# A change to a kernel

A Trainium2 kernel in Tile for eight cores. Each change is traced through the code before it is run; then its result is given, and at the end why.

## The inputs

From the reference program:

~~~python
D_MODEL = 1024
BATCH = 1
SEQ = 512
DEPTH = 2
GRID_W = 64
CTX_LEN = 256
Q_BLOCK = 128
ROPE_THETA = 10000.0
EPS = 1e-6
N_MOD = 6
N_BRANCH = 3
CONV_DIM = 512
CONV_WIDTH = 31
MLA_HEADS = 8
MLA_Q_RANK = 384
MLA_KV_RANK = 256
MLA_NOPE = 64
MLA_ROPE = 32
MLA_V = 64
MLA_QK = MLA_NOPE + MLA_ROPE
GQA_HEADS = 8
GQA_KV_HEADS = 2
GQA_HEAD_DIM = 64
GQA_GROUP = GQA_HEADS // GQA_KV_HEADS
D_FF = 2816
FFN_CONV_WIDTH = 3
MLA_SCALE = MLA_QK ** -0.5
GQA_SCALE = GQA_HEAD_DIM ** -0.5
SECTION_WIDTHS = (2 * CONV_DIM, MLA_Q_RANK, MLA_KV_RANK, MLA_ROPE,
                  GQA_HEADS * GQA_HEAD_DIM, GQA_KV_HEADS * GQA_HEAD_DIM, GQA_KV_HEADS * GQA_HEAD_DIM,
                  N_BRANCH * D_MODEL)
IN_COLS = 2 * CONV_DIM + MLA_Q_RANK + MLA_KV_RANK + MLA_ROPE + (GQA_HEADS + 2 * GQA_KV_HEADS) * GQA_HEAD_DIM + N_BRANCH * D_MODEL
kernel_name = 'hybrid_conv_mla_gqa_dit_trunk'
~~~

The reference program's inputs, by name, type and shape, before any split over the cores:

~~~text
x: bfloat16 [1, 512, 1024]
c: bfloat16 [1, 1024]
ctx: bfloat16 [1, 256, 1024]
c_ctx: bfloat16 [1024]
w_mod: bfloat16 [2, 1024, 6144]
b_mod: bfloat16 [2, 6144]
g_norm1: bfloat16 [2, 1024]
g_norm2: bfloat16 [2, 1024]
w_in: bfloat16 [2, 1024, 5536]
b_gate: bfloat16 [2, 3072]
conv_dw_w: bfloat16 [2, 31, 512]
conv_dw_b: bfloat16 [2, 512]
conv_ln_g: bfloat16 [2, 512]
conv_ln_b: bfloat16 [2, 512]
w_conv_out: bfloat16 [2, 512, 1024]
g_q_a: bfloat16 [2, 384]
w_q_b: bfloat16 [2, 384, 768]
g_kv_a: bfloat16 [2, 256]
w_kv_b: bfloat16 [2, 256, 1024]
g_mla_q: bfloat16 [2, 96]
g_mla_k: bfloat16 [2, 96]
w_mla_o: bfloat16 [2, 512, 1024]
g_gqa_q: bfloat16 [2, 64]
g_gqa_k: bfloat16 [2, 64]
w_gqa_o: bfloat16 [2, 512, 1024]
w_out: bfloat16 [2, 1024, 1024]
w_up: bfloat16 [2, 1024, 5632]
ffn_dw_w: bfloat16 [2, 3, 5632]
ffn_dw_b: bfloat16 [2, 5632]
w_down: bfloat16 [2, 2816, 1024]
~~~

## The kernel

This version passes the check below. Parts that the changes do not touch are left out, as marked.

~~~python
import ml_dtypes
import numpy as np
import concourse.bass as bass
from concourse import mybir
AF = mybir.ActivationFunctionType
ALU = mybir.AluOpType
AX = mybir.AxisListType
BF = mybir.dt.bfloat16
F32 = mybir.dt.float32
F16 = mybir.dt.float16
FR = mybir.dt.float32r
EIGHT = ("core_a", "core_b", "hbm")
EPS = 1e-6
FB = (128, 128, 96)
def input_shard_spec():
    last3 = (None, None, EIGHT)
    last2 = (None, EIGHT)
    return {
        "x": last3, "ctx": last3,
        "g_norm1": last2, "g_norm2": last2,
        "conv_dw_w": last3, "conv_dw_b": last2, "conv_ln_g": last2, "conv_ln_b": last2,
        "w_conv_out": last3,
        "w_mla_o": last3, "w_gqa_o": last3, "w_out": last3,
        "w_down": (None, EIGHT, None),
    }
def rope_tables(rot, rows, cols):
    nf = rot // 4
    inv = 1.0 / (10000.0 ** (np.arange(nf, dtype=np.float32) / nf))
    ar, ac = rows[:, None] * inv, cols[:, None] * inv
    ang = np.concatenate([ar, ar, ac, ac], axis=-1)
    return np.cos(ang).T, np.sin(ang).T
def build_consts():
# ... lines 33 to 37 left out
    cols = np.tile(np.arange(64), 8).astype(np.float32)
# ... lines 39 to 49 left out
    def __init__(self, i):
        self.i, self.name = i, "cab"[i]
        self.cond = 1 if i == 0 else 0
        self.sl = slice(256 * i, 256 * i + 256)
class Wide:
    def __init__(self, name, a, e):
        self.name, self.n, self.sl = name, e - a, slice(a, e)
        self.o = 0 if name == "c" else 2
        self.nb, self.nh = self.n // 128, self.n // 2
def kernel(tc, ins, outs):
    from contextlib import ExitStack
    with ExitStack() as es:
        K(tc, ins, outs, es).run()
class K:
# ... lines 64 to 74 left out
        self.C, self.X = Wide("c", 0, 256), Wide("x", 256, 768)
# ... lines 76 to 79 left out
    def big(self, dtype=F32):
        return self.pb.tile([128, 512], F32, name="big", tag="big")
    def small(self, dtype=F32, cols=512):
        return self.pb.tile([128, cols], dtype, name="sml", tag="big")
    def dst(self, name, shape, dtype=F16):
        if name not in self.dsts:
            self.dsts[name] = self.ex.tile(shape, dtype, name=name)
        return self.dsts[name]
    def gather(self, out, in_, pat, rearr=False, sizes=None):
        cc = self.cc
        sem = cc.sems[self.nsem]
        self.nsem += 1
        kw = {"rearrange": pat, "sizes": sizes} if rearr else {"repeat": pat}
        inc = cc.remote_dma_broadcast_einops(out, in_, remote_sem=sem, **kw)
        cc.wait_inc(sem, inc, acquire=[out])
    def rsq(self, out, ssq, scale, n, P=128):
        nc = self.nc
        v = self.wk2.tile([128, 32], F32, name="rsqv")
        nc.vector.tensor_scalar(v[0:P, 0:n], ssq, scale, EPS, ALU.mult, ALU.add)
        nc.gpsimd.tensor_tensor(out, v[0:P, 0:n], self.nhalf[0:P, 0:n], ALU.pow)
    def setup(self):
# ... lines 101 to 104 left out
        self.wrm = const.tile([128, 128], BF, name="wrm")
        nc.gpsimd.memset(self.wrm[:], 0.0)
        self.ones32 = const.tile([128, 1], F32, name="ones32")
        nc.vector.memset(self.ones32[:], 1.0)
        self.nhalf = const.tile([128, 32], F32, name="nhalf")
        nc.vector.memset(self.nhalf[:], -0.5)
        self.ones = const.tile([128, 1], BF, name="ones")
        nc.vector.memset(self.ones[:], 1.0)
        thw = const.tile([128, 1], F32, name="thw")
        nc.scalar.activation(thw[:], self.ones32[:], AF.Tanh)
        self.c1 = const.tile([128, 194], BF, name="c1")
# ... lines 116 to 118 left out
        self.p2 = const.tile([128, 112], F32, name="p2")
        nc.gpsimd.memset(self.p2[:], 0.0)
        s1 = const.tile([16, 128], BF, name="s1")
        s1b = const.tile([16, 128], BF, name="s1b")
        xin = self.wk.tile([128, 6, 128], BF, name="xin")
# ... lines 124 to 133 left out
        self.W = {}
        self.setup0()
        self.p1 = const.tile([128, 16], F32, name="p1")
        self.xT = const.tile([128, 768], F32, name="xT")
# ... lines 138 to 140 left out
        sq = self.wkb.tile([128, 512], BF, name="sq", tag="wb")
        sqc = self.wkb.tile([128, 512], BF, name="sq", tag="wb")
# ... lines 143 to 146 left out
        pc = const.tile([128, 16], F32, name="pcond")
        nc.vector.tensor_copy(pc[:], pt[:, 0:16])
        pc = pc[:]
        th = const.tile([128, 16], F32, name="thc")
        nc.scalar.activation(th[:], pc, AF.Tanh, scale=0.5)
        self.stats("st", [(sqc, 2), (sq, 4)])
        sc = const.tile([128, 16], F32, name="scf")
        nc.vector.scalar_tensor_tensor(sc[:], th[:], 1.0, pc, ALU.add, ALU.mult)
        self.sc = const.tile([128, 8, 2, 2], BF, name="sc")
# ... lines 156 to 163 left out
        nc.scalar.copy(self.p1[:], pt[:, 0:16])
    def warm(self, n, k=4):
        ps = self.big()
        r = self.wrm
        for _ in range(n):
            self.nc.tensor.matmul(ps[:, 0:128 * k], r[:], r[:].unsqueeze(1).to_broadcast([128, k, 128]), start=True, stop=True)
    def idents(self):
        nc, const = self.nc, self.const
        self.identr = const.tile([128, 128], FR, name="identr")
        nc.vector.tensor_copy(self.identr[:], self.ident)
        self.identh = const.tile([128, 128], F16, name="identh")
        nc.vector.tensor_copy(self.identh[:], self.ident)
    def idents2(self):
        nc, const = self.nc, self.const
        self.sel = const.tile([128, 2], F16, name="sel")
        nc.vector.tensor_copy(self.sel[:], self.c1[:, 128:130])
        self.identf = const.tile([128, 128], F32, name="identf")
        nc.vector.tensor_copy(self.identf[:], self.ident)
        self.negid = const.tile([128, 128], BF, name="negid")
        nc.gpsimd.tensor_scalar(self.negid[:], self.ident, -1.0, None, ALU.mult)
        for br, P in (("m", 97), ("g", 65)):
            nc.scalar.copy(self.dsts["qk" + br][P - 1:P, 1, :], self.ones32[P - 1:P, :].to_broadcast([1, 768]))
    def load_wmod0(self, b0, b1, tag):
        t = self.wp.tile([128, b1 - b0, 8, 128], BF, name=f"w_mod0{b0}", tag=tag)
        if b0:
            self.hold(t)
        src = self.ins["w_mod"][0].rearrange("(k p) (j c) -> p j k c", p=128, j=6)
        for j in range(b0, b1):
            self.wmod[j] = t[:, j - b0]
            self.nc.sync.dma_start(out=t[:, j - b0], in_=src[:, j, :, bass.ds(self.pid * 128, 128)])
    def load_wmod(self):
        w = self.wmod_1 = self.wp.tile([128, 8, 768], BF, name="w_mod", tag="modup")
        self.hold(w)
        src = self.ins["w_mod"][1].rearrange("(k p) c -> p k c", p=128)
        for k in range(0, 8, 2):
            self.nc.sync.dma_start(out=w[:, k:k + 2, :], in_=src[:, k:k + 2, bass.ds(self.pid * 768, 768)])
    def hold(self, tile):
        ap = tile[:]
        while len(ap.shape) > 2:
            ap = ap[:, 0]
        self.nc.gpsimd.memset(ap[0:1, 0:1], 0.0)
    def param_loads(self):
        nc, ins, const, pid = self.nc, self.ins, self.const, self.pid
        ld = nc.sync.dma_start
        self.s2 = s2 = const.tile([12, 128], BF, name="s2")
        nc.gpsimd.memset(s2[:], 0.0)
        self.s4 = const.tile([16, 352], BF, name="s4")
        self.s2a = const.tile([10, 128], BF, name="s2a")
        self.s3 = s3 = const.tile([32, 128], BF, name="s3")
        nc.gpsimd.memset(s3[:], 0.0)
        self.gr = gr = const.tile([1, 2, 320], BF, name="grow")
        self.own = const.tile([96, 192], F32, name="own")
# ... lines 216 to 229 left out
    def setup2(self):
# ... lines 231 to 233 left out
        for i, M in enumerate(FB):
            nc.tensor.transpose(pt[0:M, 16 + 16 * i:32 + 16 * i], self.s4[:, 128 * i:128 * i + M], self.ident[0:16, 0:16])
        nc.tensor.transpose(pt[:, 80:112], self.s3[:, :], self.ident[0:32, 0:32])
        self.p2h = const.tile([128, 112], F32, name="p2h")
# ... lines 238 to 243 left out
    def setup1(self):
# ... lines 245 to 247 left out
        self.p2a = const.tile([128, 10], F32, name="p2a")
        nc.scalar.copy(self.p2a[:], pt[:, 0:10])
        self.gb = const.tile([96, 2, 320], F32, name="gb")
        on = const.tile([1, 96], BF, name="onerow")
# ... lines 252 to 256 left out
    def setup0(self):
        nc, const = self.nc, self.const
        for br in "mg":
            nc.gpsimd.memset(self.dsts["v" + br][:], 1.0)
        self.y2 = {}
        for S in (self.C, self.X):
            y = const.tile([128, S.n + 32], F16, name="y2" + S.name)
            nc.gpsimd.memset(y[:], 0.0)
            self.y2[S.name] = y
    def P(self, l, nm, i=0, half=False, P=128):
        c = {"bg": 3 * l + i, "dwb": 6 + l, "lng": 8 + l, "lnb": 10 + l, "fw": 16 + 16 * (i // 12) + i % 12 + 6 * l, "fb": 28 + 16 * (i // 4) + i % 4 + 2 * l}[nm]
        t = self.p2h if half else self.p2
        return t[0:P, c:c + 1]
    def mod_tiles(self, l):
        if l not in self.mod:
            self.mod[l] = (self.const.tile([128, 6, 2], F32, name=f"mod{l}"), self.const.tile([128, 2, 2], F32, name=f"modA{l}"),
                           self.const.tile([128, 2], F32, name=f"g1h{l}"))
        return self.mod[l]
    def mod_derive(self, l, b0, b1):
        nc = self.nc
        m, A, g1h = self.mod[l]
        for i, (j, g) in enumerate(((1, 12), (4, 14))):
            if b0 <= j < b1:
                nc.vector.tensor_scalar(A[:, i, :], m[:, j, :], 1.0, self.p1[:, g + l:g + l + 1], ALU.add, ALU.mult)
        if b1 > 2:
            nc.vector.tensor_scalar(g1h[:], m[:, 2, :], 0.5, None, ALU.mult)
    def mods0(self, b0, b1):
        nc = self.nc
        ps = self.small()
        for b in range(b0, b1):
            for k in range(8):
                nc.tensor.matmul(ps[:, 4 * b:4 * b + 4], self.wmod[b][:, k, :], self.sc[:, k].rearrange("p a s -> p (a s)"), start=(k == 0 and b == b0), stop=(k == 7 and b == b1 - 1))
        m, A, g1h = self.mod_tiles(0)
        pv = ps[:, 0:24].rearrange("p (b a s) -> p b a s", a=2, s=2)
        mb = m[:, b0:b1]
        nc.vector.tensor_tensor(mb, pv[:, b0:b1, 0, :], self.p1[:, b0:b1].unsqueeze(2).to_broadcast([128, b1 - b0, 2]), ALU.add)
        nc.vector.tensor_tensor(mb, pv[:, b0:b1, 1, :], mb, ALU.add)
        self.mod_derive(0, b0, b1)
    def mods(self):
        nc = self.nc
        w = self.wmod_1
        ps = self.small()
        for k in range(8):
            for b in range(6):
                nc.tensor.matmul(ps[:, 4 * b:4 * b + 4], w[:, k, 128 * b:128 * b + 128], self.sc[:, k].rearrange("p a s -> p (a s)"), start=(k == 0 and b == 0), stop=(k == 7 and b == 5))
        pay = self.wk.tile([128, 6, 2], F32, name="modpay")
        pv = ps[:, 0:24].rearrange("p (b a s) -> p b a s", a=2, s=2)
        nc.vector.tensor_tensor(pay[:], pv[:, :, 0, :], self.p1[:, 6:12].unsqueeze(2).to_broadcast([128, 6, 2]), ALU.add)
        nc.vector.tensor_tensor(pay[:], pv[:, :, 1, :], pay[:], ALU.add)
        self.gather(self.dsts["modall"][:], pay[:].rearrange("p b s -> p (b s)"), "R p f -> S p R f")
    def mods_own(self):
        nc = self.nc
        m, _, _ = self.mod_tiles(1)
        vpid = nc.vector.partition_id()
        view = self.dsts["modall"][:].rearrange("p r f -> p (r f)").rearrange("p (j r s) -> p j r s", r=8, s=2)
        nc.vector.tensor_copy(m[:].unsqueeze(2), view[:, :, bass.ds(vpid, 1), :])
        self.mod_derive(1, 0, 6)
    def wtile(self, name, shape, hold=True, tag=None):
        t = self.W[name] = self.wp.tile(shape, BF, name=name, tag=tag or name)
        if hold:
            self.hold(t)
        return t
    def win(self, l):
        return self.ins["w_in"][l].rearrange("(k p) c -> p k c", p=128)
    SECS = (("kva", 384, 288), ("qa", 0, 384), ("gk", 1184, 256), ("gq", 672, 512))
    def weights_a0(self, l=0, hold=False, secs=(0, 1)):
        if 0 in secs:
            self.wlat = {}
        for i in secs:
            nm, c0, w = self.SECS[i]
            t = self.wlat[nm] = self.wtile("w_" + nm, [128, 8, w], hold)
            for k in ((0, 4) if w < 512 else (0, 2, 4, 6)):
                e = k + (4 if w < 512 else 2)
                self.nc.sync.dma_start(out=t[:, k:e, :], in_=self.win(l)[:, k:e, 1024 + c0:1024 + c0 + w])
            if l == 0 and nm == "qa":
                for _ in range(7):
                    next(self.plg)
    def weights_a1(self, l, hold):
        nc, ins = self.nc, self.ins
        wkvb = self.wtile("w_kvb", [128, 2, 1024], hold)
        nc.sync.dma_start(out=wkvb[:], in_=ins["w_kv_b"][l].rearrange("(k p) c -> p k c", p=128))
        wqb = self.wtile("w_qb", [128, 3, 768], hold)
        nc.sync.dma_start(out=wqb[:], in_=ins["w_q_b"][l].rearrange("(k p) c -> p k c", p=128))
    def weights_b(self, l, hold):
        nc, pid = self.nc, self.pid
        glu = self.wtile("w_glu", [128, 8, 128], hold)
        for h in range(2):
            nc.sync.dma_start(out=glu[:, :, 64 * h:64 * h + 64], in_=self.win(l)[:, :, bass.ds(pid * 64 + 512 * h, 64)])
    def weights_c(self, l):
        nc, ins, pid = self.nc, self.ins, self.pid
        g = self.wtile("w_gate", [128, 8, 384])
        for b in range(3):
            nc.sync.dma_start(out=g[:, :, 128 * b:128 * b + 128], in_=self.win(l)[:, :, bass.ds(pid * 128 + 2464 + 1024 * b, 128)])
    def weights_c2(self, l):
        nc, ins = self.nc, self.ins
        wc = self.wtile("w_co", [128, 8, 128])
        for h in range(2):
            nc.sync.dma_start(out=wc[64 * h:64 * h + 64], in_=ins["w_conv_out"][l].rearrange("(k p) c -> p k c", p=64))
        wo = self.wtile("w_o", [128, 8, 128])
        nc.sync.dma_start(out=wo[0:64], in_=ins["w_mla_o"][l].rearrange("(k p) c -> p k c", p=64))
        nc.sync.dma_start(out=wo[64:128], in_=ins["w_gqa_o"][l].rearrange("(k p) c -> p k c", p=64))
        wout = self.wtile("w_out", [128, 8, 128])
        nc.sync.dma_start(out=wout[:], in_=ins["w_out"][l].rearrange("(k p) c -> p k c", p=128))
    def weights_d0(self, l):
        nc, ins = self.nc, self.ins
        dn = self.wtile("w_dn", [128, 3, 1024])
        for i in range(3):
            nc.sync.dma_start(out=dn[0:FB[i], i, :], in_=ins["w_down"][l, 128 * i:128 * i + FB[i], :])
    def weights_d(self, l):
        nc, ins, pid = self.nc, self.ins, self.pid
        up = self.wtile("w_up", [128, 8, 2, 352], True, "modup")
        src = ins["w_up"][l].rearrange("(k p) c -> p k c", p=128)
        for k in range(0, 8, 4):
            for h in range(2):
                nc.sync.dma_start(out=up[:, k:k + 4, h, :], in_=src[:, k:k + 4, bass.ds(pid * 352 + 2816 * h, 352)])
    def diags(self, l):
        diag = self.W["diag"] = self.wp.tile([128, 16, 64], BF, name="diag")
        for t, n, c in ((0, 15, 80 + 15 * l), (15, 1, 110 + l)):
            self.nc.vector.tensor_tensor(diag[:, t:t + n], self.c1[:, 130:194].unsqueeze(1).to_broadcast([128, n, 64]),
                                         self.p2h[:, c:c + n].unsqueeze(2).to_broadcast([128, n, 64]), ALU.mult)
    def square(self, sl, eng):
        sq = self.wkb.tile([128, 512], BF, name="sq", tag="wb")
        n = sl.stop - sl.start
        xs = self.xT[:, sl]
        if eng == "act":
            self.nc.scalar.activation(sq[:, 0:n], xs, AF.Square)
        else:
            self.nc.vector.tensor_tensor(sq[:, 0:n], xs, xs, ALU.mult)
        return sq
    def stats(self, name, sqs):
        nc = self.nc
        nb = sum(b for _, b in sqs)
        ps = self.small()
        c = 0
        for sq, k in sqs:
            for b in range(k):
                nc.tensor.matmul(ps[:, c:c + 1], sq[:, 128 * b:128 * b + 128], self.ones[:], start=True, stop=True)
                c += 1
        pay = self.wk2.tile([128, 8], F32, name="stpay")
        nc.vector.tensor_copy(pay[:, 0:nb], ps[:, 0:nb])
        self.gather(self.dsts[name][:], pay[:, 0:nb], "R p f -> S p R f")
    def norm_r(self, name, nb):
        nc = self.nc
        ssq = self.wk2.tile([128, 8], F32, name="ssq")
        nc.vector.tensor_reduce(ssq[:, 0:nb], self.dsts[name][:].rearrange("p r b -> p b r"), AX.X, ALU.add)
        v = self.wk2.tile([128, 8], F32, name="rsv")
        nc.vector.tensor_scalar(v[:, 0:nb], ssq[:, 0:nb], 1.0 / 1024, EPS, ALU.mult, ALU.add)
        rb = self.wk2.tile([128, 8], FR, name="rbn", bufs=3)
        nc.gpsimd.tensor_tensor(rb[:, 0:nb], v[:, 0:nb], self.nhalf[:, 0:nb], ALU.pow)
        return rb
    def norm_bc(self, rb, b0):
        nc = self.nc
        bc = self.big()
        for b in range(2):
            nc.tensor.matmul(bc[:, 128 * b:128 * b + 128], rb[:, b0 + b:b0 + b + 1].to_broadcast([128, 128]), self.identr[:], start=True, stop=True)
        return bc
    def norm1(self, l, S, bc):
        nc = self.nc
        m, A, _ = self.mod[l]
        t = self.wkf.tile([128, 512], F32, name="nt", tag="wf")
        nc.vector.scalar_tensor_tensor(t[:, 0:256], self.xT[:, S.sl], A[:, 0, S.cond:S.cond + 1], bc[:, 0:256], ALU.mult, ALU.mult)
        bias = m[:, 0, S.cond:S.cond + 1]
        hv = self.hpay[:, :, :, 32 * S.i:32 * S.i + 32]
        tv = t[:, 0:256].rearrange("p (s c) -> p s c", s=8)
        nc.scalar.activation(hv[:, :, 0, :], tv, AF.Identity, bias=bias)
        return lambda: nc.vector.scalar_tensor_tensor(hv[:, :, 1, :], tv, bias, hv[:, :, 0, :], ALU.add, ALU.subtract)
    def send_h1(self, l, mid=None):
        self.gather(self.dsts["ht"][:], self.hpay[:], "R p S i c -> S p R i c", True)
        if mid:
            mid()
        for i in range(l, 3):
            self.gather(self.dsts["e1"][:, :, 256 * i:256 * i + 256], self.hpay[:, :, 0, 32 * i:32 * i + 32], "R p a c -> S p R (a c)")
    def norm2(self, l, S, bc):
        nc = self.nc
        t = self.wkf.tile([128, 512], F32, name="nt", tag="wf")
        m, A, _ = self.mod[l]
        nc.vector.scalar_tensor_tensor(t[:, 0:256], self.xT[:, S.sl], A[:, 1, S.cond:S.cond + 1], bc[:, 0:256], ALU.mult, ALU.mult)
        h = self.wk.tile([128, 256], F16, name="hown" + S.name)
        nc.scalar.activation(h[:], t[:, 0:256], AF.Identity, bias=m[:, 3, S.cond:S.cond + 1])
        return h
    def send_h2(self, S, h, parts=((0, 256),)):
        for a, e in parts:
            self.gather(self.dsts["e2"][:, :, S.sl.start + a:S.sl.start + e], h[:, a:e], "R p c -> S p R c")
    def rope_gains(self, l):
        nc = self.nc
        self.tab = {}
        for nm, g0, nope, rot, c0 in (("mq", 0, 64, 32, 0), ("mk", 96, 64, 32, 0), ("gq", 192, 0, 64, 64), ("gk", 256, 0, 64, 64)):
            d = nope + rot
            g = self.gb[:, l, g0:g0 + d]
            C = self.wk.tile([96, d], F32, name="tc" + nm)
# ... lines 447 to 449 left out
            Sn = self.wk.tile([96, rot], F32, name="ts" + nm)
# ... lines 451 to 456 left out
    def rope(self, out, src, nm, nh, nope, tab=None):
# ... lines 458 to 462 left out
        sw = self.wkf.tile([96, 512], F32, name="sw", tag="wf")
# ... lines 464 to 470 left out
    def qkv(self, l):
        nc, W = self.nc, self.W
        ht = self.dsts["ht"]
        T = 96
        def sec(nm):
            w = self.wlat[nm]
            wd = w.shape[2]
            ps = self.big()
            for k in range(8):
                ni = 1 if nm == "gq" else 2
                for i in range(ni):
                    wi = 128 if nm == "gk" and i else wd
                    nc.tensor.matmul(ps[0:T, 0:wi], ht[:, k, i, :], w[:, k, 0:wi], start=(k == 0 and i == 0), stop=(k == 7 and i == ni - 1))
            return ps
        ms = self.wk.tile([T, 32], F32, name="ms")
        rs = self.wk.tile([T, 32], F32, name="rs")
        ep = self.wk.tile([T, 32], F32, name="ep")
        new = lambda nm, dt=F32, w=512: self.wkf.tile([T, w], dt, name=nm, tag="wf")
        def rsqrt(a, b):
            nc.vector.tensor_scalar(ep[:, a:b], ms[:, a:b], EPS, None, ALU.add)
            nc.gpsimd.tensor_tensor(rs[:, a:b], ep[:, a:b], self.nhalf[0:T, a:b], ALU.pow)
        def bc(ap, h, d):
            return ap.unsqueeze(2).to_broadcast([T, h, d])
        def tr(src, h, d, ps, c):
            nc.tensor.matmul(ps[0:d, c * T:c * T + T], src[:, h, :], self.identr[0:T, 0:T], start=True, stop=True)
# ... lines 496 to 505 left out
        la = self.wk.tile([T, 640], F32, name="latn")
        nc.scalar.activation(la[:, 0:384], pqa[0:T, 0:384], AF.Identity, scale=rs[:, 0:1])
        nc.vector.tensor_scalar(la[:, 384:640], pkva[0:T, 0:256], rs[:, 1:2], None, ALU.mult)
        kr = self.wk.tile([T, 32], F32, name="krt")
# ... lines 510 to 512 left out
        vp = self.wk.tile([T, 8, 64], F16, name="vpay", tag="vpay", bufs=2)
# ... lines 514 to 518 left out
        tk = self.wk.tile([T, 2, 64], F32, name="tgk")
# ... lines 520 to 526 left out
        lh = self.wk.tile([128, 5, T], F16, name="lath")
# ... lines 528 to 547 left out
        trk = self.wk.tile([T, 2, 64], FR, name="trgk")
# ... lines 549 to 556 left out
        vp = self.wk.tile([T, 8, 64], F16, name="vpay", tag="vpay", bufs=2)
# ... lines 558 to 560 left out
        for c, s_ in sqs:
            nc.vector.tensor_reduce(ms[:, c:c + 4], s_, AX.X, ALU.add)
        yield "up"
        gp = self.wk.tile([64, 8, 2, T], FR, name="gpay", tag="xp", bufs=2)
        ps = self.big()
# ... lines 566 to 585 left out
        rsqrt(4, 12)
        yield "gqa"
        tm = []
        for b in range(2):
# ... lines 590 to 599 left out
        for b in range(2):
            o = heads(new("trmq", FR)[:, 0:384], 96)
            nc.vector.tensor_tensor(o, tm[b], bc(rs[:, 4 + 4 * b:8 + 4 * b], 4, 96), ALU.mult)
            trm.append(o)
        yield "mla"
        mp = self.wk.tile([96, 8, 2, T], FR, name="mlapay", tag="xp", bufs=2)
        for i, src in ((1, trm2), (0, trm)):
# ... lines 607 to 613 left out
    def att_max(self, S, br, b):
        nc = self.nc
        P = 96 if br == "m" else 64
# ... lines 617 to 619 left out
        if b == 0:
            self.nm[S.i, br] = self.wk2.tile([128, 2], BF, name="nm", bufs=6)
        nm = self.nm[S.i, br]
        mx = self.wk2.tile([128, 2], F32, name="mx")
        for j, (a, e) in enumerate(parts):
            ps = self.big()
            nc.tensor.matmul(ps[:, 0:e - a], qk[0:P, 0, q0 + 128 * b:q0 + 128 * b + 128], qk[0:P, 1, a:e], start=True, stop=True)
            nc.vector.reduce_max(nm[:, b:b + 1] if S.cond else mx[:, j:j + 1], ps[:, 0:e - a], axis=AX.X)
        if not S.cond:
            nc.vector.tensor_tensor(nm[:, b:b + 1], mx[:, 0:1], mx[:, 1:2], ALU.max)
    def att_row(self, S, br, eng):
        nc = self.nc
        nm = self.nm[S.i, br]
        P = 96 if br == "m" else 64
        pm = self.small()
        for b in range(2):
            nc.tensor.matmul(pm[P:P + 1, 128 * b:128 * b + 128], nm[:, b:b + 1], self.negid[:], start=True, stop=True, tile_position=(0, P))
        (nc.scalar.copy if eng == "act" else nc.vector.tensor_copy)(self.dsts["qk" + br][P:P + 1, 0, S.sl], pm[P:P + 1, 0:256])
    def att_steps(self, S, br, queue, lead, done):
# ... lines 639 to 643 left out
        def pv(b, p):
            for q in range(2):
                nc.tensor.matmul(po[:, 65 * q:65 * q + 65], p[:, 128 * q:128 * q + 128], va[:, b, 0:65], start=(b == 0 and q == 0), stop=(b == nch - 1 and q == 1))
            if b == nch - 1:
                done(self.att_norm(po))
        for b in range(nch):
            ps = self.big()
            nc.tensor.matmul(ps[:, 0:256], qk[:, 1, 128 * b:128 * b + 128], qk[:, 0, S.sl], start=True, stop=True)
            p = self.wkb.tile([128, 512], BF, name="p", tag="wb")
# ... lines 653 to 657 left out
    def attention(self, items, lead=3, lag=3):
        queue, late, n, fill = [], [], 0, []
        def tick(force=False):
            while late and (force or late[0][0] <= n):
                late.pop(0)[1]()
        for it in items:
            if callable(it):
                it()
                continue
            if isinstance(it, list):
                while fill:
                    fill.pop(0)()
                fill = it
                continue
            S, br, act = it
            for _ in self.att_steps(S, br, queue, lead, lambda o, act=act: late.append((n + (lag if br == "m" else 9), lambda: act(o)))):
                n += 1
                tick()
                if fill:
                    fill.pop(0)()
        while queue:
            queue.pop(0)()
        return lambda: tick(True)
    def att_norm(self, po):
        nc = self.nc
        ov = po[:, 0:130].rearrange("p (q d) -> p q d", d=65)
        rc = self.wk2.tile([128, 2, 1], F32, name="rc")
        nc.vector.reciprocal(rc[:], ov[:, :, 64:65])
        o = self.wk2.tile([128, 2, 64], F16, name="onorm", bufs=3)
        nc.vector.tensor_tensor(o[:], ov[:, :, 0:64], rc[:].to_broadcast([128, 2, 64]), ALU.mult)
        return o
    def att_out(self, S, br, o, opay):
        nc = self.nc
        o0 = 0 if br == "m" else 64
        pt = self.small(F16, 1024)
        for q in range(2):
            nc.tensor.transpose(pt[o0:o0 + 64, 128 * q:128 * q + 128], o[:, q, :], self.identh[:])
        nc.scalar.copy(opay[o0:o0 + 64, :].rearrange("p (r b t) -> p b r t", r=8, t=16),
                       pt[o0:o0 + 64, 0:256].rearrange("p (b r t) -> p b r t", r=8, t=16))
    def proj(self, ps, w, c0, M, h, n):
        for k in range(8):
            self.nc.tensor.matmul(ps[0:M, 0:n], w[:, k, c0:c0 + M], h[:, k, :], start=(k == 0), stop=(k == 7))
    def conv_glu(self, l, S):
        nc, W = self.nc, self.W
        n, nh = S.n, S.nh
        ps = self.big()
        self.proj(ps, W["w_glu"], 0, 128, self.dsts["e1"][:, :, S.sl], n)
        th = self.wkb.tile([64, 512], F16, name="gth", tag="wb")
        nc.scalar.activation(th[:, 0:n], ps[64:128, 0:n], AF.Tanh, scale=0.5)
        y = self.y2[S.name]
        nc.vector.scalar_tensor_tensor(y[0:64, 15:15 + n], th[:, 0:n], 1.0, ps[0:64, 0:n], ALU.add, ALU.mult)
        nc.vector.tensor_copy(y[64:128, 14:14 + n], y[0:64, 15:15 + n])
    def conv_taps(self, l, S):
        nc, W = self.nc, self.W
        n, nh = S.n, S.nh
        y = self.y2[S.name]
        pc = self.big()
        for t in range(16):
            for hf in range(2):
                nc.tensor.matmul(pc[64 * hf:64 * hf + 64, 0:nh], W["diag"][:, t, :], y[:, 2 * t + nh * hf:2 * t + nh * hf + nh], start=(t == 0), stop=(t == 15))
        yb = self.wk.tile([128, nh], F16, name="yb" + S.name)
        sq = self.wk2.tile([128, 256], BF, name="ysq")
        nc.scalar.activation(yb[:], pc[:, 0:nh], AF.Identity, bias=self.P(l, "dwb"))
        nc.scalar.activation(sq[:, 0:nh], pc[:, 0:nh], AF.Square, bias=self.P(l, "dwb"))
        return yb, sq
    def conv_sums(self, S, yb, sq):
        nc = self.nc
        nh = S.nh
        hb = nh // 128
        st = self.small()
        hb = nh // 128
        for i, (t, sel) in enumerate(((yb, self.sel), (sq, self.selb))):
            for b in range(hb):
                c = i * S.nb + 2 * b
                nc.tensor.matmul(st[:, c:c + 2], t[:, 128 * b:128 * b + 128], sel, start=True, stop=True)
        nc.vector.tensor_copy(self.lnpay[:, :, S.o:S.o + S.nb], st[:, 0:2 * S.nb].rearrange("p (i b) -> p i b", i=2))
        if S.o:
            self.gather(self.dsts["ln"][:], self.lnpay[:].rearrange("p i b -> p (i b)"), "R p f -> S p R f")
    def conv_r(self):
        nc = self.nc
        s = self.wk2.tile([128, 2, 6], F32, name="lns")
        nc.vector.tensor_reduce(s[:].rearrange("p i b -> p (i b)"), self.dsts["ln"][:].rearrange("p r b -> p b r"), AX.X, ALU.add)
        d = nc.vector
        v = self.wk2.tile([128, 4, 6], F32, name="lnv4")
# ... lines 742 to 748 left out
    def conv_r2(self, s, r):
        d = self.nc.vector
        rb = self.wk2.tile([128, 2, 6], F16, name="lnrb")
        d.tensor_copy(rb[:, 0], r)
        d.scalar_tensor_tensor(rb[:, 1], r, -1.0, s[:, 0], ALU.mult, ALU.mult)
        return rb
    def conv_b(self, l, S, yb, rb):
# ... lines 756 to 764 left out
        t = self.wkf.tile([128, 512], F32, name="lnt", tag="wf")
        nc.vector.tensor_tensor(t[:, 0:nh], yb[:], bc[:, 0:nh], ALU.mult)
        nc.vector.tensor_tensor(t[:, 0:nh], t[:, 0:nh], bc[:, nh:2 * nh], ALU.add)
        v = self.wkf.tile([128, 512], F32, name="lnv", tag="wf")
        nc.gpsimd.tensor_scalar(v[:, 0:nh], t[:, 0:nh], self.P(l, "lng", half=True), self.P(l, "lnb", half=True), ALU.mult, ALU.add)
        return v
    def conv_c(self, l, S, v):
        nc = self.nc
        nh = S.nh
        th = self.wkf.tile([128, 512], F32, name="lnth", tag="wf")
        nc.scalar.activation(th[:, 0:nh], v[:, 0:nh], AF.Tanh)
        ypay = self.wk.tile([128, nh], F16, name="ypay" + S.name)
        nc.vector.scalar_tensor_tensor(ypay[:], th[:, 0:nh], 1.0, v[:, 0:nh], ALU.add, ALU.mult)
        ya = self.dst("y" + S.name, [128, 8, nh])
        self.gather(ya[:], ypay[:], "R p c -> S p R c")
    def gate_tile(self, S):
        return self.wk.tile([128, 3, S.n], F16, name="gate" + S.name, tag="gate" + S.name)
    def gates(self, l, S, T, blocks=(0, 1, 2)):
        nc = self.nc
        n = S.n
        for b in blocks:
            ps = self.big()
            self.proj(ps, self.W["w_gate"], 128 * b, 128, self.dsts["e1"][:, :, S.sl], n)
            nc.scalar.activation(T[:, b, :], ps[:, 0:n], AF.Tanh, scale=0.5, bias=self.P(l, "bg", b, True))
    def merge_a(self, l, S, T, mid=None):
        nc, W = self.nc, self.W
# ... lines 791 to 793 left out
        for k in range(8):
# ... lines 795 to 797 left out
            if mid and k == 3:
                self.warm(1)
                mid()
        u = self.wk.tile([128, n], F16, name="mu0" + S.name)
# ... lines 802 to 804 left out
    def merge(self, l, S, T, u0):
        nc, W = self.nc, self.W
        oa = self.dsts["e2"]
        u = [self.wkb.tile([128, 512], F16, name=f"mu{i}", tag="wb") for i in range(2)]
        po = [self.big(), self.big()]
        for k in range(8):
            for i in range(2):
                sl = slice(64 * i, 64 * i + 64)
                nc.tensor.matmul(po[i][:, 0:256], W["w_o"][sl, k, :], oa[sl, k, S.sl], start=(k == 0), stop=(k == 7))
        for i in range(2):
            nc.vector.scalar_tensor_tensor(u[i][:, 0:256], T[:, 1 + i, :], 1.0, po[i][:, 0:256], ALU.add, ALU.mult)
            if i == 0:
                nc.vector.tensor_tensor(u[0][:, 0:256], u[0][:, 0:256], u0, ALU.add)
        mp = self.wk2.tile([128, 256], F16, name="mpay")
        nc.vector.tensor_tensor(mp[:], u[0][:, 0:256], u[1][:, 0:256], ALU.add)
        self.gather(self.dsts["e1"][:, :, S.sl], mp[:], "R p c -> S p R c")
    def outproj(self, l, S):
        nc = self.nc
        ps = self.big()
        self.proj(ps, self.W["w_out"], 0, 128, self.dsts["e1"][:, :, S.sl], 256)
        xt = self.xT[:, S.sl]
        nc.vector.scalar_tensor_tensor(xt, ps[:, 0:256], self.mod[l][2][:, S.cond:S.cond + 1], xt, ALU.mult, ALU.add)
    def ffn_up(self, l, S, mid=None):
        nc, up = self.nc, self.W["w_up"]
        h = self.dsts["e2"]
        a, e = {0: (0, 256), 1: (256, 513), 2: (511, 768)}[S.i]
        n, o = e - a, S.sl.start - a
        lo, hi = 1 - o, min(256, n - o - 1)
        F = self.wk2.tile([128, 3, 256], F16, name="F", bufs=3)
        for i, M in enumerate(FB):
            pss, cs = [], []
            for hf in (1, 0):
                ps = self.big()
                for k in range(8):
                    nc.tensor.matmul(ps[0:M, 0:n], up[:, k, hf, 128 * i:128 * i + M], h[:, k, a:e], start=(k == 0), stop=(k == 7))
                half = hf == 1
                w = [self.P(l, "fw", 12 * i + 2 * t + hf, half, M) for t in range(3)]
                c = self.wkf.tile([128, 256], F32, name=f"cv{hf}", tag="wf")
                nc.scalar.activation(c[0:M, :], ps[0:M, o:o + 256], AF.Identity, scale=w[1], bias=self.P(l, "fb", 4 * i + hf, half, M))
                pss.append((ps, w))
                cs.append(c)
                if mid and i == 0 and hf:
                    mid()
            for (ps, w), c in zip(pss, cs):
                nc.vector.scalar_tensor_tensor(c[0:M, lo:256], ps[0:M, lo + o - 1:o + 255], w[0], c[0:M, lo:256], ALU.mult, ALU.add)
            for (ps, w), c in zip(pss, cs):
                nc.vector.scalar_tensor_tensor(c[0:M, 0:hi], ps[0:M, o + 1:o + 1 + hi], w[2], c[0:M, 0:hi], ALU.mult, ALU.add)
            self.ffn_gate()
            self.pend = (F, i, M, cs)
        return F
    def ffn_gate(self):
        nc = self.nc
        if self.pend is None:
            return
        F, i, M, (g, a) = self.pend
        self.pend = None
        th = self.wkb.tile([128, 512], F16, name="fth", tag="wb")
        nc.scalar.activation(th[0:M, 0:256], g[0:M, :], AF.Tanh)
        nc.vector.scalar_tensor_tensor(g[0:M, :], th[0:M, 0:256], 1.0, g[0:M, :], ALU.add, ALU.mult)
        nc.gpsimd.tensor_tensor(F[0:M, i, :], g[0:M, :], a[0:M, :], ALU.mult)
    def ffn_down(self, l, S, F):
        nc, dn = self.nc, self.W["w_dn"]
        rp = self.wk.tile([128, 8, 256], F16, name="rspay", tag="xp", bufs=2)
        for j in range(0, 8, 2):
            ps = self.big()
            for jj in range(2):
                for i, M in enumerate(FB):
                    nc.tensor.matmul(ps[:, 256 * jj:256 * jj + 256], dn[0:M, i, 128 * (j + jj):128 * (j + jj) + 128], F[0:M, i, :], start=(i == 0), stop=(i == 2))
            sv = ps[:].rearrange("p (j c) -> p j c", j=2)
            if j % 4:
                nc.vector.tensor_copy(rp[:, j:j + 2, :], sv)
            else:
                nc.scalar.copy(rp[:, j:j + 2, :], sv)
        self.gather(self.dsts["e1"][:, :, S.sl], rp[:], "R p S c -> S p R c", True)
    def ffn_res(self, l, S, out=None):
        nc = self.nc
        ra = self.dsts["e1"]
        ps = self.big()
        for k in range(8):
            nc.tensor.matmul(ps[:, 0:256], self.identh[:], ra[:, k, S.sl], start=(k == 0), stop=(k == 7))
        xt = self.xT[:, S.sl]
        nc.vector.scalar_tensor_tensor(xt if out is None else out, ps[:, 0:256], self.mod[l][0][:, 5, S.cond:S.cond + 1], xt, ALU.mult, ALU.add)
    def declare(self):
        self.dst("modall", [128, 8, 12], F32)
        self.dst("ht", [128, 8, 2, 96])
        self.dst("qkm", [97, 2, 768], FR)
        self.dst("qkg", [65, 2, 768], FR)
        self.dst("vm", [128, 6, 66])
        self.dst("vg", [128, 6, 66])
        self.dst("e1", [128, 8, 768])
        self.dst("e2", [128, 8, 768])
        self.dst("st", [128, 8, 6], F32)
        for S in self.S:
            self.dst("st" + S.name, [128, 8, 2], F32)
        for W in (self.C, self.X):
            self.dst("y" + W.name, [128, 8, W.nh])
        self.hpay = self.wk.tile([128, 8, 2, 96], F16, name="hpay")
        self.dst("ln", [128, 8, 12], F32)
        self.lnpay = self.wk.tile([128, 2, 6], F32, name="lnpay")
        self.mod = {}
        self.pend = None
    def run(self):
        tc, nc = self.tc, self.nc
        self.declare()
        with tc.collective(replica_groups=[list(range(8))], shared_outs=[t[:] for t in self.dsts.values()], sems=56) as cc:
            self.cc = cc
            ms = tc.manual_schedule()
            ms.__enter__()
            self.setup()
            for l in range(2):
                self.layer(l)
            flat = self.dsts["e2"].bitcast(BF)[:].rearrange("p r c -> p (r c)") if False else self.dsts["e2"][:].rearrange("p r c -> p (r c)").bitcast(BF)
            oas = []
            for S in self.S[1:]:
                xb = self.wkb.tile([128, 512], BF, name="xb", tag="wb")
                self.ffn_res(1, S, xb[:, 0:256])
                pt = self.small(BF, 1024)
                for b in range(2):
                    nc.tensor.transpose(pt[:, 128 * b:128 * b + 128], xb[:, 128 * b:128 * b + 128], self.ident)
                op = self.wk2.tile([128, 2, 128], BF, name="op")
                nc.vector.tensor_copy(op[:], pt[:, 0:256].rearrange("p (b c) -> p b c", c=128))
                oa = flat[:, 2048 * (S.i - 1):2048 * S.i].rearrange("p (b c) -> p b c", b=2)
                self.gather(oa, op[:], "R p b c -> S p b (R c)")
                oas.append(oa)
            nc.gpsimd.tensor_copy(oas[0][0:1, 0, 0:1], oas[0][0:1, 0, 0:1])
            ms.__exit__(None, None, None)
        ov = self.outs[0][0].rearrange("(h b p) c -> h p b c", h=2, p=128)
        for h, oa in enumerate(oas):
            (nc.sync, nc.scalar)[h].dma_start(out=ov[h], in_=oa)
    def until(self, gen, mark):
        for m in gen:
            if m == mark:
                break
    def layer(self, l):
        C, X = self.C, self.X
        c, a, b = self.S
        SS = self.S[l:]
        if l == 0:
            self.plg = self.param_loads()
            next(self.plg)
            self.idents()
            self.weights_a0(0, True)
            self.mods0(0, 2)
            rb = self.norm_r("st", 6)
            bcs = [self.norm_bc(rb, 2 * i) for i in range(3)]
            los = [self.norm1(0, S, bcs[S.i]) for S in SS]
            for lo in los:
                lo()
            self.warm(11)
            self.send_h1(0, lambda: self.weights_a0(0, True, (2, 3)))
            self.idents2()
            self.weights_a1(0, True)
            self.weights_b(0, True)
            for _ in self.plg:
                pass
        else:
            rb, los = {}, {}
            def res(S):
                self.ffn_res(0, S)
                return self.square(S.sl, "act")
            sc = res(c)
            sa = res(a)
            self.stats("stc", [(sc, 2)])
            self.stats("sta", [(sa, 2)])
            sb = res(b)
            rc = self.norm_r("stc", 2)
            self.stats("stb", [(sb, 2)])
            self.warm(1)
            ra = self.norm_r("sta", 2)
            lo = [self.norm1(1, c, self.norm_bc(rc, 0)), self.norm1(1, a, self.norm_bc(ra, 0))]
            rb = self.norm_r("stb", 2)
            self.warm(4)
            lo[0]()
            lo[1]()
            self.norm1(1, b, self.norm_bc(rb, 0))()
            self.warm(10)
            self.send_h1(1)
        self.weights_c(l)
        q = self.qkv(l)
        self.until(q, "kva")
        if l == 0:
            self.setup1()
        self.rope_gains(l)
        if l:
            self.diags(l)
        T = {W.name: self.gate_tile(W) for W in ((C, X) if l == 0 else (X,))}
        yb, u = {}, {}
        self.until(q, "lat")
        if l == 0:
            self.until(q, "up")
            self.conv_glu(l, C)
            self.setup2()
            self.until(q, "gqa")
            self.load_wmod()
            self.until(q, "mla")
            self.conv_glu(l, X)
            self.gates(l, X, T["x"], (0, 1))
            self.until(q, None)
            self.diags(l)
        else:
            self.gates(l, X, T["x"], (0,))
            self.until(q, "up")
            self.conv_glu(l, X)
            self.until(q, "gqa")
            self.warm(3)
            yb["x"] = self.conv_taps(l, X)
            self.until(q, "mla")
            self.gates(l, X, T["x"], (1,))
            self.conv_sums(X, *yb["x"])
            self.warm(3)
            self.until(q, None)
        self.weights_c2(l)
        op = {S.i: self.wk.tile([128, 256], F16, name="opay" + S.name) for S in SS}
        self.nm, cv = {}, {}
        W2 = (C, X) if l == 0 else (X,)
        def conv_r():
            cv["r"] = self.conv_r()
        def conv_b():
            rc = self.conv_r2(*cv["r"])
            for W in W2:
                cv[W.name] = self.conv_b(l, W, yb[W.name][0], rc)
        def conv_c():
            for W in W2:
                self.conv_c(l, W, cv[W.name])
        def mx(S, br, *bs):
            return lambda: [self.att_max(S, br, b) for b in bs or (0, 1)]
        def row(S, br):
            return lambda: self.att_row(S, br, "act")
        def gate(W, *blocks):
            return lambda: self.gates(l, W, T[W.name], blocks)
        def G(S):
            return S, "g", lambda o: self.att_out(S, "g", o, op[S.i])
        def M(S):
            def f(o):
                self.att_out(S, "m", o, op[S.i])
                self.gather(self.dsts["e2"][:, :, S.sl], op[S.i][:], "R p c -> S p R c")
            return S, "m", f
        def loads():
            self.weights_d0(l)
            self.weights_d(l)
        def nop():
            pass
        def both(*fs):
            return lambda: [f() for f in fs]
        def w1():
            self.warm(1, 2)
        if l == 0:
            def taps(W):
                def f():
                    yb[W.name] = self.conv_taps(l, W)
                return f
            def sums():
                self.conv_sums(C, *yb["c"])
                self.conv_sums(X, *yb["x"])
            def load0():
                self.load_wmod0(2, 5, "w_dn")
                self.load_wmod0(5, 6, "mod05")
            def mods1():
                self.mods()
                self.weights_d(l)
            def mods0():
                self.mods0(2, 6)
            rest = self.attention([
                mx(c, "g"), mx(a, "g"), gate(X, 2), row(c, "g"), taps(C), row(a, "g"), taps(X),
                [mx(b, "g", 0), mx(b, "g", 1), both(sums, load0), mx(c, "m"), row(b, "g"), gate(C, 0), mods1, both(mx(a, "m", 0), conv_r),
                 mx(a, "m", 1), gate(C, 1), both(mx(b, "m", 0), row(c, "m")), mx(b, "m", 1), w1, gate(C, 2)],
                G(c), G(a), G(b), [row(a, "m"), conv_b, w1, w1, nop, conv_c, row(b, "m"), w1, mods0, w1, w1, w1], M(c), M(a), M(b)])
        else:
            loads()
            rest = self.attention([
                mx(a, "g"), mx(b, "g"), gate(X, 2), row(a, "g"), row(b, "g"),
                [conv_r, mx(a, "m", 0), w1, mx(a, "m", 1), w1, conv_b, mx(b, "m", 0), w1, row(a, "m"), mx(b, "m", 1), conv_c, w1],
                G(a), G(b), [nop, w1, nop, row(b, "m")], M(a), M(b)])
        def merge(S):
            W = C if S.cond else X
            x0 = S.sl.start - W.sl.start
            self.merge(l, S, T[W.name][:, :, x0:x0 + 256], u[W.name][:, x0:x0 + 256])
        def outp(S):
            self.outproj(l, S)
            return self.square(S.sl, "act")
        def stat(S, sq):
            self.stats("st" + S.name, [(sq, 2)])
        def norms2(*SS):
            for S in SS:
                rr[S.i] = self.norm_r("st" + S.name, 2)
        def h2(S):
            return self.norm2(l, S, self.norm_bc(rr[S.i], 0))
        rr = {}
        F = {}
        if l == 0:
            u["c"] = self.merge_a(l, C, T["c"], rest)
            merge(c)
            u["x"] = self.merge_a(l, X, T["x"])
            merge(a)
            merge(b)
            sc = outp(c)
            self.warm(2)
            stat(c, sc)
            self.warm(1)
            sa = outp(a)
            self.warm(2)
            stat(a, sa)
            norms2(c)
            sb = outp(b)
            self.warm(2)
            hc = h2(c)
            stat(b, sb)
            self.send_h2(c, hc)
            norms2(a)
            self.warm(1)
            ha = h2(a)
            norms2(b)
            self.send_h2(a, ha)
            self.warm(4)
            def last():
                self.send_h2(b, h2(b))
                self.mods_own()
            F[0] = self.ffn_up(l, c, last)
            self.weights_d0(l)
            self.weights_a0(1, True, (0, 1, 2, 3))
            self.weights_a1(1, True)
            self.weights_b(1, True)
            F[1] = self.ffn_up(l, a)
            self.ffn_down(l, c, F[0])
            F[2] = self.ffn_up(l, b)
            self.ffn_gate()
            self.ffn_down(l, a, F[1])
            self.ffn_down(l, b, F[2])
        else:
            u["x"] = self.merge_a(l, X, T["x"], rest)
            merge(a)
            merge(b)
            self.warm(2)
            sa = outp(a)
            self.warm(2)
            sb = outp(b)
            stat(a, sa)
            self.warm(2)
            norms2(a)
            stat(b, sb)
            self.warm(2)
            norms2(b)
            ha = h2(a)
            self.send_h2(a, ha)
            self.send_h2(b, h2(b), ((0, 2), (2, 256)))
            self.warm(7)
            F[1] = self.ffn_up(l, a)
            F[2] = self.ffn_up(l, b)
            self.ffn_gate()
            self.ffn_down(l, a, F[1])
            self.ffn_down(l, b, F[2])
~~~

## The check

Each version is built for the chip and then run in the instruction-level simulator with its race detector on. The run must end, and the outputs must be finite and agree with the reference within bounds. A version can fail by a data race, a semaphore race, a deadlock, NaN or inf, wrong values, a read of memory that it has not written, or a refusal by the build. The simulator fills memory that was never written with NaN and refuses most reads of bytes that still belong to an earlier tile. Tile gives a tile its slot at its first write; tiles of one tag take their slots in the order in which the code first writes them, while other ready work may be reordered; a deadlock over slots is found when the kernel is built.

## Change 1, to the kernel above

~~~diff
--- before.py
+++ after.py
@@ -1002,18 +1002,17 @@
             self.until(q, None)
             self.diags(l)
         else:
+            self.warm(2)
+            self.until(q, "up")
             self.gates(l, X, T["x"], (0,))
-            self.until(q, "up")
+            self.until(q, "gqa")
+            self.until(q, "mla")
             self.conv_glu(l, X)
-            self.until(q, "gqa")
-            self.warm(3)
-            yb["x"] = self.conv_taps(l, X)
-            self.until(q, "mla")
             self.gates(l, X, T["x"], (1,))
-            self.conv_sums(X, *yb["x"])
-            self.warm(3)
+            self.warm(2)
             self.until(q, None)
-        self.weights_c2(l)
+        if l == 0:
+            self.weights_c2(l)
         op = {S.i: self.wk.tile([128, 256], F16, name="opay" + S.name) for S in SS}
         self.nm, cv = {}, {}
         W2 = (C, X) if l == 0 else (X,)
@@ -1039,20 +1038,17 @@
                 self.att_out(S, "m", o, op[S.i])
                 self.gather(self.dsts["e2"][:, :, S.sl], op[S.i][:], "R p c -> S p R c")
             return S, "m", f
-        def loads():
-            self.weights_d0(l)
-            self.weights_d(l)
         def nop():
             pass
+        def taps(W):
+            def f():
+                yb[W.name] = self.conv_taps(l, W)
+            return f
         def both(*fs):
             return lambda: [f() for f in fs]
         def w1():
             self.warm(1, 2)
         if l == 0:
-            def taps(W):
-                def f():
-                    yb[W.name] = self.conv_taps(l, W)
-                return f
             def sums():
                 self.conv_sums(C, *yb["c"])
                 self.conv_sums(X, *yb["x"])
@@ -1070,11 +1066,14 @@
                  mx(a, "m", 1), gate(C, 1), both(mx(b, "m", 0), row(c, "m")), mx(b, "m", 1), w1, gate(C, 2)],
                 G(c), G(a), G(b), [row(a, "m"), conv_b, w1, w1, nop, conv_c, row(b, "m"), w1, mods0, w1, w1, w1], M(c), M(a), M(b)])
         else:
-            loads()
+            def sums():
+                self.conv_sums(X, *yb["x"])
+                self.weights_c2(l)
+                self.weights_d(l)
             rest = self.attention([
-                mx(a, "g"), mx(b, "g"), gate(X, 2), row(a, "g"), row(b, "g"),
-                [conv_r, mx(a, "m", 0), w1, mx(a, "m", 1), w1, conv_b, mx(b, "m", 0), w1, row(a, "m"), mx(b, "m", 1), conv_c, w1],
-                G(a), G(b), [nop, w1, nop, row(b, "m")], M(a), M(b)])
+                mx(a, "g"), gate(X, 2), row(a, "g"), taps(X),
+                [mx(b, "g", 0), mx(b, "g", 1), sums, row(b, "g"), mx(a, "m", 0), w1, mx(a, "m", 1), w1, mx(b, "m", 0), conv_r, row(a, "m"), mx(b, "m", 1)],
+                G(a), G(b), [w1, conv_b, w1, w1, row(b, "m"), conv_c, w1, w1], M(a), M(b)])
         def merge(S):
             W = C if S.cond else X
             x0 = S.sl.start - W.sl.start
@@ -1119,8 +1118,8 @@
             def last():
                 self.send_h2(b, h2(b))
                 self.mods_own()
+                self.weights_d0(l)
             F[0] = self.ffn_up(l, c, last)
-            self.weights_d0(l)
             self.weights_a0(1, True, (0, 1, 2, 3))
             self.weights_a1(1, True)
             self.weights_b(1, True)
@@ -1147,6 +1146,7 @@
             ha = h2(a)
             self.send_h2(a, ha)
             self.send_h2(b, h2(b), ((0, 2), (2, 256)))
+            self.weights_d0(l)
             self.warm(7)
             F[1] = self.ffn_up(l, a)
             F[2] = self.ffn_up(l, b)
~~~

### Trace

1. The hunks, in order.
 - Layer 1 `qkv` phase: `warm(2)`, gates block 0 after "up", `conv_glu(l, X)` and gates block 1 after "mla", `warm(2)`. `conv_taps` and `conv_sums` leave. Touches PSUM tag "big", `e1`, `y2["x"]`, tag "wb".
 - `weights_c2(1)` leaves this point (tags w_co, w_o, w_out).
 - `loads` disappears; `taps` is defined for both layers.
 - Layer 1 attention list: `taps(X)` before the first list; `sums` now holds the `ln` gather, `weights_c2` and `weights_d` (tag modup). New order for `mx`, `row`, `conv_r`, `conv_b`, `conv_c`.
 - Layer 0: `weights_d0(0)` moves into `last()` (tag w_dn).
 - Layer 1: `weights_d0(1)` moves after the `e2` sends.

2. First hunk, PSUM. Could an extra "big" tile be pinned while `qkv` holds its own? `warm(2)` writes one tile with two matmul groups and has no other reader. `gates(..., (0,))` writes one and drains it with `nc.scalar.activation(T[:, b, :], ps[:, 0:n], AF.Tanh...)`. `conv_glu` writes one, read by ACT and DVE at once. None survives the call, so at each pause the demand is one slot at a time. The old code took one there too: gates at "lat", `conv_glu` at "up". The unseen body of `qkv` is held at "mla" with one transient tile per call in both versions. No cycle arises from the visible lines.

3. Does `conv_glu` at "mla" still precede its reader? It writes `y[0:64, 15:527]`, then `y[64:128, 14:526]`. `conv_taps` reads `y[:, 2t + 256*hf : +256]`. At t=0, hf=0 the columns are 0:256; at t=7, hf=1 they are 270:526; at t=15, hf=1 they are 286:542, inside 544 columns. The margins were zeroed by `nc.gpsimd.memset(y[:], 0.0)` in `setup0`. `taps(X)` runs in the attention item list, which follows the whole `qkv` block. The writes come first in code order and the overlap gives the dependency.

4. Is `diag` still alive at the later taps? `self.diags(l)` for l=1 runs after `rope_gains`, and no later `diags` call follows. The slot has no competing first write.

5. Can another core overwrite `e1` before the later `conv_glu` reads it? The next remote writer is the gather in `merge`, `self.gather(self.dsts["e1"][:, :, S.sl], mp[:], ...)`. A core issues that after receiving attention output from all cores, and each sender's output is made by PE work after its `conv_glu` and gates matmuls. The Trainium skill's TensorE page states that MATMULs start and complete in program order, so the `e1` reads end before the send. Block 2 of the gates, `gate(X, 2)`, reads `e1` later still and also comes before the first G item.

6. Item list of layer 1, names first. `taps` now closes over `yb` and `l`, and `conv_taps` returns `(yb, sq)`, so `*yb["x"]` in `sums` unpacks two tiles. `sums` is defined in both branches. No use of `loads` remains. `taps(X)` runs before the first list, hence `yb["x"]` exists when `sums` is called.

7. Trips of the loop. Keys span 768, or 6 chunks of 128, while the loop in `att_steps` is `for b in range(nch)`; the lines setting `nch` and the yield are left out. With 6 steps each, G(a) and G(b) pop 12 entries, exactly the list length. Step 1 `mx(b,"g",0)`, step 2 `mx(b,"g",1)`, step 3 `sums`, step 4 `row(b,"g")`, step 6 `w1`, step 10 `conv_r`, step 11 `row(a,"m")`, step 12 `mx(b,"m",1)`. Even with fewer pops, `while fill: fill.pop(0)()` empties the list before the next one, so all m maxima exist before M(a).

8. Is `row(b,"g")` before G(b)? It is entry 4 and G(a) has 6 steps, so row 64 of `qkg` at columns 512:768 is written before G(b)'s first `qk[:, 0, S.sl]`. G(a) reads its query columns 256:512 and key plane 1, disjoint from that write. `row(a,"g")` ran before G(a). `row(b,"g")` needs both columns of `nm`; entries 1 and 2 fill them. `bs or (0, 1)` with `(0,)` gives only block 0, and block 0 creates the `nm` tile before block 1.

9. Second list: `w1, conv_b, w1, w1, row(b,"m"), conv_c, w1, w1`, 8 entries. M(a) pops the first 6, so `row(b,"m")` is entry 5 and precedes M(b). Its maxima ended in entry 12 of the first list. `conv_c` is entry 6, so the `yx` gather precedes `merge_a`. M(b) pops the other 2.

10. Slots held longer. `ysq` lives from `taps` to `sums`, across G(a) steps 1 to 3; no other `ysq` writer is there. `nm` has four tiles in layer 1 against bufs=6. `lns` and `lnv4` live from `conv_r` to `conv_b`; no other writer of those names lies between. `v` from `conv_b`, tag "wf", waits for `conv_c` over two warms and a row; the row takes no "wf" slot. `conv_c` then takes one more "wf" slot, no more than the earlier list did. The three `onorm` tiles depend on `n` and the lags only: G(a) and G(b) due at n=17, M(a) completes near 21, so at most two or three are live, and lists do not move `n`.

11. Conv chain data. `sums` writes `lnpay[:, :, 2:6]` and gathers `ln` since `S.o` is 2; columns 0:2 hold layer 0 values, written by `conv_sums(C, ...)`. `conv_r` at entry 10 follows that gather's `wait_inc(..., acquire=[out])`. Could a peer's `ln` write meet this core's layer 0 `conv_r`? The peer has first to receive this core's layer 0 FFN and layer 1 `ht` sends, which come after it. The later placement only widens the gap.

12. Semaphores. `self.nsem` advances once per gather. Layer 1 still has one `ln`, one `yx`, the same M, merge, stats and h2 gathers; weight loads use no `cc.sems`. The count against `sems=56` is unchanged and no entry is reused. All cores share the program, so indices match.

13. Weights in `sums`. `w_co`, `w_o`, `w_out`: `hold` writes one element on GpSimd, which waits for layer 0 readers in `merge_a`, `merge` and `outproj`, all earlier. First layer 1 reader is `merge_a`, after attention. `wo[0:64]` and `wo[64:128]` and both halves of `wc` are written as before. `w_up` with tag modup waits for layer 0 `ffn_up(l, b)`, earlier; its first reader is layer 1 `ffn_up`. Does a GpSimd hold block something its own release needs? Releases lie entirely in layer 0, so no cycle.

14. `w_dn` tag. Order of first writes: `load_wmod0(0, 2, "w_dn")`, `load_wmod0(2, 5, "w_dn")`, `weights_d0(0)`, `weights_d0(1)`. The readers of the `load_wmod0(2, 5, "w_dn")` tile are in `mods0(2, 6)`, an attention fill. `last` runs once, at `mid and i == 0 and hf`, well after that. `ffn_down(l, c, F[0])` reads later. In layer 1 the hold waits for layer 0 `ffn_down` reads and precedes layer 1 `ffn_down`. Rows 96:128 of block 2 are unwritten, but readers use `dn[0:M, i, ...]` with M=96.

15. Space and operands: no tag, shape or pool is new, and every instruction is one already in the code with the same engine and memory. PSUM use by fills is transient per call; `po` stays across steps just as before.

16. Weighing. No fault follows from the printed lines. The riskiest new access is the late `conv_glu` read of `e1` and the taps behind it; the dependency of the peer's merge on this core's later PE work closes it. The residual risk is in slot pressure inside the left-out parts of `qkv` and `att_steps`. The forecast is that the version passes.

Verdict before the run: it passes the check (chance of passing: 86 in 100).

### Result

The version passed the check.

## Why change 1 passed

A near version produced NaN or inf:

~~~text
concourse.bass_interp.WorkerFailure: Worker process crashed during simulation: 5 (exit code 1), 6 (exit code 1)
Worker 5 raised bass_rust.NonfiniteError: dt.float32@big_2724_set:[[512, 128], [1, 256]]_acted has 1 nonfinite elements, 0.0030517578125%
(The other workers' errors are in this exception's `raised`, and on stderr.)
~~~

From that version to this one:

~~~diff
--- before.py
+++ after.py
@@ -1074,5 +1074,5 @@
                 mx(a, "g"), gate(X, 2), row(a, "g"), taps(X),
                 [mx(b, "g", 0), mx(b, "g", 1), sums, row(b, "g"), mx(a, "m", 0), w1, mx(a, "m", 1), w1, mx(b, "m", 0), conv_r, row(a, "m"), mx(b, "m", 1)],
-                G(a), G(b), [w1, conv_b, w1, w1, nop, conv_c, row(b, "m"), w1, w1], M(a), M(b)])
+                G(a), G(b), [w1, conv_b, w1, w1, row(b, "m"), conv_c, w1, w1], M(a), M(b)])
         def merge(S):
             W = C if S.cond else X
~~~

The place most easily broken is where `row(b,"m")` sits in the second fill list. `att_row` writes row 96 of `qkm`, the negated maxima, at `b`'s query columns. Every score matmul of M(b) reads that row through `qk[:, 0, S.sl]`. The code's rule is that `attention` runs one fill entry after each yielded step, and a list does not wait for the item that needs it.

With 6 key chunks per item (`nch` is left out, but keys span 768), M(a) runs entries 1 to 6. The list `[w1, conv_b, w1, w1, row(b, "m"), conv_c, w1, w1]` has the row as entry 5, so it is written before M(b)'s first score matmul.

The near version's list put it seventh, behind `nop` and `conv_c`, so M(b)'s chunk 0 was traced first. Row 96 then still held layer 0's value, which is finite but not this layer's maximum. The likely result is an exponent too large for one score. The message fits: an activation over a [128, 256] view of a `big` tile had 1 nonfinite element, and 1/32768 is the printed 0.00305%, on worker 5; worker 6 crashed too. Which chunk it was is likely, not named.

In layer 0 the row is also entry 7, but M(c) and M(a) both run before M(b) there, so M(c)'s steps add the pops.

On a chip. No chip run of this version is shown, and a pass in the simulator leaves that open.

The trace in hindsight. The forecast was right. Step 9 decided it: the second list has 8 entries, M(a) pops 6, and `row(b,"m")` at entry 5 precedes M(b). Step 7's count of 12 entries against 12 pops also recounts correctly, and step 8 closes the same question for `row(b,"g")`. Both counts rest on 6 steps per item, whose lines in `att_steps` are left out; the near version's failure at entry 7 agrees with that number. Step 10's timing of the `onorm` tiles also leans on those lines. Step 16 ranks "the late `conv_glu` read of `e1`" as the riskiest access, while the near run points to the row's place, which step 9 had already closed. The pass shows that the slot pressure left open in `qkv` and `att_steps` causes no deadlock in the build.

To carry over. When fill work between attention items is reordered, count one entry per step of each item and check that every row write is popped before the first matmul of the item that reads it. A row left from the previous layer is not caught as unwritten memory.
